# Latency trims at the phase boundaries of a hybrid HGRN2 and sparse-attention block: prologue order, query up-projection start, MLP transpose order, first mask position and split final store

A Trainium2 kernel in raw Bass, reviewed for correctness before it was run.

## The reference

~~~python
import math
import jax, jax.numpy as jnp
from jax import lax
import numpy as np
D_MODEL = 1024
BATCH = 1
SEQ = 512
DEPTH = 1
HG_HEADS = 4
HG_DIM = 128
HG_WIDTH = HG_HEADS * HG_DIM
HG_CHUNK = 64
AT_HEADS = 8
AT_KV_GROUPS = 2
AT_HEAD_DIM = 64
AT_WIDTH = AT_HEADS * AT_HEAD_DIM
AT_KV_WIDTH = AT_KV_GROUPS * AT_HEAD_DIM
Q_LORA = 256
IDX_HEADS = 8
IDX_DIM = 64
TOPK_MAX = 256
Q_BLOCK = 128
REL_BUCKETS = 32
REL_MAX_DIST = 128
D_FF = 4 * D_MODEL
EPS = 1e-6
IN_WIDTHS = (HG_WIDTH, HG_WIDTH, HG_WIDTH, HG_WIDTH,
             Q_LORA, AT_KV_WIDTH, AT_KV_WIDTH,
             IDX_DIM, IDX_HEADS,
             D_MODEL, D_MODEL)
IN_COLS = sum(IN_WIDTHS)
kernel_name = "hybrid_hgrn2_dsa_gated_block"
def _split_points():
    pts, acc = [], 0
    for w in IN_WIDTHS[:-1]:
        acc += w
        pts.append(acc)
    return tuple(pts)
def rms_norm(x, g):
    xf = x.astype(jnp.float32)
    y = xf * lax.rsqrt(jnp.mean(xf * xf, axis=-1, keepdims=True) + EPS)
    return (y * g.astype(jnp.float32)).astype(x.dtype)
def layer_norm(x, g, b):
    xf = x.astype(jnp.float32)
    mu = jnp.mean(xf, axis=-1, keepdims=True)
    var = jnp.mean(jnp.square(xf - mu), axis=-1, keepdims=True)
    y = (xf - mu) * lax.rsqrt(var + EPS)
    return (y * g.astype(jnp.float32) + b.astype(jnp.float32)).astype(x.dtype)
def hgrn2_lower_bounds(lb_logits):
    p = jax.nn.softmax(lb_logits.astype(jnp.float32), axis=0)
    return jnp.cumsum(p, axis=0)
def hgrn2_mixer(q, f_logit, i, lb):
    B, T, _ = q.shape
    C = HG_CHUNK
    n = T // C
    f = lb + (1.0 - lb) * jax.nn.sigmoid(f_logit.astype(jnp.float32))
    log_f = jnp.log(f)
    k = 1.0 - f
    def to_chunks(a):
        return a.astype(jnp.float32).reshape(B, n, C, HG_HEADS, HG_DIM).transpose(1, 0, 3, 2, 4)
    qc, kc, vc, gc = to_chunks(q), to_chunks(k), to_chunks(i), to_chunks(log_f)
    causal = jnp.tril(jnp.ones((C, C), dtype=bool))[:, :, None]
    def step(S, inp):
        qt, kt, vt, gt = inp
        b = jnp.cumsum(gt, axis=2)
        o_inter = jnp.einsum('bhtd,bhde->bhte', qt * jnp.exp(b), S)
        diff = b[:, :, :, None, :] - b[:, :, None, :, :]
        decay = jnp.exp(jnp.where(causal, diff, -jnp.inf))
        A = jnp.einsum('bhtd,bhsd,bhtsd->bhts', qt, kt, decay)
        o = o_inter + jnp.einsum('bhts,bhse->bhte', A, vt)
        b_last = b[:, :, -1:, :]
        S = jnp.exp(b_last[:, :, 0, :])[..., None] * S + \
            jnp.einsum('bhsd,bhse->bhde', kt * jnp.exp(b_last - b), vt)
        return S, o
    S0 = jnp.zeros((B, HG_HEADS, HG_DIM, HG_DIM), jnp.float32)
    _, o = lax.scan(step, S0, (qc, kc, vc, gc))
    return o.transpose(1, 0, 3, 2, 4).reshape(B, T, HG_WIDTH)
def t5_bucket(dist):
    max_exact = REL_BUCKETS // 2
    large = max_exact + (jnp.log(jnp.maximum(dist, 1).astype(jnp.float32) / max_exact)
                         / math.log(REL_MAX_DIST / max_exact)
                         * (REL_BUCKETS - max_exact)).astype(jnp.int32)
    large = jnp.minimum(large, REL_BUCKETS - 1)
    return jnp.where(dist < max_exact, dist, large)
def dsa_mixer(q, q_idx, w_idx, k, v, k_idx, rel_bias):
    B, T, _ = q.shape
    G, R, dh = AT_KV_GROUPS, AT_HEADS // AT_KV_GROUPS, AT_HEAD_DIM
    topk = min(TOPK_MAX, T // 4)
    nb = T // Q_BLOCK
    qb_all = q.reshape(B, nb, Q_BLOCK, G, R, dh).transpose(1, 0, 2, 3, 4, 5)
    qi_all = q_idx.reshape(B, nb, Q_BLOCK, IDX_HEADS, IDX_DIM).transpose(1, 0, 2, 3, 4)
    wi_all = w_idx.reshape(B, nb, Q_BLOCK, IDX_HEADS).transpose(1, 0, 2, 3)
    pos_all = jnp.arange(T, dtype=jnp.int32).reshape(nb, Q_BLOCK)
    key_pos = jnp.arange(T, dtype=jnp.int32)
    gather = jax.vmap(lambda a, ix: a[ix])
    def block(inp):
        qb, qib, wb, tpos = inp
        rel = jax.nn.relu(jnp.einsum('bqhd,bsd->bqhs', qib, k_idx).astype(jnp.float32) * (IDX_DIM ** -0.5))
        score = jnp.einsum('bqh,bqhs->bqs', wb.astype(jnp.float32) * (IDX_HEADS ** -0.5), rel)
        causal = key_pos[None, :] <= tpos[:, None]
        score = jnp.where(causal[None], score, -jnp.inf)
        _, idx = lax.top_k(score, topk)
        kg = gather(k, idx)
        vg = gather(v, idx)
        logits = jnp.einsum('bqgrd,bqkgd->bqgrk', qb, kg).astype(jnp.float32) * (dh ** -0.5)
        dist = tpos[None, :, None] - idx
        bias = rel_bias[t5_bucket(jnp.maximum(dist, 0))]
        bias = bias.reshape(B, Q_BLOCK, topk, G, R).transpose(0, 1, 3, 4, 2).astype(jnp.float32)
        valid = (dist >= 0)[:, :, None, None, :]
        logits = jnp.where(valid, logits + bias, -jnp.inf)
        p = jax.nn.softmax(logits, axis=-1).astype(v.dtype)
        o = jnp.einsum('bqgrk,bqkgd->bqgrd', p, vg)
        return o.reshape(B, Q_BLOCK, AT_WIDTH)
    out = lax.map(block, (qb_all, qi_all, wi_all, pos_all))
    return out.transpose(1, 0, 2, 3).reshape(B, T, AT_WIDTH)
def setup_inputs(seed: int = 0) -> dict:
    key = jax.random.key(seed)
    ks = jax.random.split(key, 20)
    f32 = jnp.float32
    def w(k, shape, fan_in):
        return jax.random.normal(k, shape, f32) * (fan_in ** -0.5)
    def gain(k, shape):
        return 1.0 + 0.02 * jax.random.normal(k, shape, f32)
    return {
        "x": jax.random.normal(ks[0], (BATCH, SEQ, D_MODEL), f32),
        "attn_norm_g": gain(ks[1], (DEPTH, D_MODEL)),
        "w_in": w(ks[2], (DEPTH, D_MODEL, IN_COLS), D_MODEL),
        "hgrn_lb_logits": jax.random.normal(ks[3], (DEPTH + 1, HG_WIDTH), f32),
        "hgrn_norm_g": gain(ks[4], (DEPTH, HG_WIDTH)),
        "w_up_hgrn": w(ks[5], (DEPTH, HG_WIDTH, D_MODEL), HG_WIDTH),
        "q_norm_g": gain(ks[6], (DEPTH, Q_LORA)),
        "w_uq": w(ks[7], (DEPTH, Q_LORA, AT_WIDTH), Q_LORA),
        "w_iq": w(ks[8], (DEPTH, Q_LORA, IDX_HEADS * IDX_DIM), Q_LORA),
        "idx_k_norm_g": gain(ks[9], (DEPTH, IDX_DIM)),
        "idx_k_norm_b": 0.02 * jax.random.normal(ks[10], (DEPTH, IDX_DIM), f32),
        "rel_bias": 0.5 * jax.random.normal(ks[11], (REL_BUCKETS, AT_HEADS), f32),
        "w_up_attn": w(ks[12], (DEPTH, AT_WIDTH, D_MODEL), AT_WIDTH),
        "w_o": w(ks[13], (DEPTH, D_MODEL, D_MODEL), D_MODEL),
        "mlp_norm_g": gain(ks[14], (DEPTH, D_MODEL)),
        "w_mlp_in": w(ks[15], (DEPTH, D_MODEL, D_FF), D_MODEL),
        "w_mlp_out": w(ks[16], (DEPTH, D_FF, D_MODEL), D_FF),
        "final_norm_g": gain(ks[17], (D_MODEL,)),
    }
def reference(x, attn_norm_g, w_in, hgrn_lb_logits, hgrn_norm_g, w_up_hgrn, q_norm_g, w_uq,
              w_iq, idx_k_norm_g, idx_k_norm_b, rel_bias, w_up_attn, w_o, mlp_norm_g,
              w_mlp_in, w_mlp_out, final_norm_g):
    B, T, _ = x.shape
    splits = _split_points()
    lbs = hgrn2_lower_bounds(hgrn_lb_logits)
    for l in range(DEPTH):
        h = rms_norm(x, attn_norm_g[l])
        proj = h @ w_in[l]
        (hq, hf, hi, hg, cq, ak, av, ik, iw, gate_a, gate_b) = jnp.split(proj, splits, axis=-1)
        oa = hgrn2_mixer(hq, hf, hi, lbs[l]).astype(x.dtype)
        oa = rms_norm(oa.reshape(B, T, HG_HEADS, HG_DIM),
                      hgrn_norm_g[l].reshape(HG_HEADS, HG_DIM)).reshape(B, T, HG_WIDTH)
        oa = oa * jax.nn.silu(hg)
        cq = rms_norm(cq, q_norm_g[l])
        aq = cq @ w_uq[l]
        iq = cq @ w_iq[l]
        ik = layer_norm(ik, idx_k_norm_g[l], idx_k_norm_b[l])
        ob = dsa_mixer(aq, iq, iw,
                       ak.reshape(B, T, AT_KV_GROUPS, AT_HEAD_DIM),
                       av.reshape(B, T, AT_KV_GROUPS, AT_HEAD_DIM),
                       ik, rel_bias)
        mix = jax.nn.sigmoid(gate_a) * (oa @ w_up_hgrn[l]) + jax.nn.sigmoid(gate_b) * (ob @ w_up_attn[l])
        x = x + mix @ w_o[l]
        hm = rms_norm(x, mlp_norm_g[l])
        x = x + jnp.square(jax.nn.relu(hm @ w_mlp_in[l])) @ w_mlp_out[l]
    return rms_norm(x, final_norm_g)
_drawn_inputs = setup_inputs
def setup_inputs(seed=0):
    import zlib
    import numpy as np
    out = dict(_drawn_inputs(seed))
    spreads = {}
    factors = {'hgrn_norm_g': 8.0,
     'q_norm_g': 6.429,
     'idx_k_norm_g': 6.682,
     'idx_k_norm_b': 7.197,
     'mlp_norm_g': 3.286,
     'final_norm_g': 2.863}
    for name, (base, spread) in spreads.items():
        noise = np.random.default_rng([zlib.crc32(name.encode()), seed]).standard_normal(out[name].shape)
        drawn = base * np.exp(spread * noise) if base else spread * noise
        out[name] = __import__('jax').numpy.asarray(drawn.astype(out[name].dtype))
    for name, factor in factors.items():
        out[name] = (out[name] * factor).astype(out[name].dtype)
    return out
~~~

## The kernel before

This version passed the check below.

Parts that the change does not touch are left out, as marked.

~~~python
from contextlib import ExitStack
import numpy as np
import concourse.bass as bass
from concourse import mybir
F32 = mybir.dt.float32
F32R = mybir.dt.float32r
I32 = mybir.dt.int32
ALU = mybir.AluOpType
ACT = mybir.ActivationFunctionType
AX = mybir.AxisListType
P = 128
T = 512
D = 1024
NT = T // P
KD_ = D // P
HG = 4
HGW = HG * P
C = P
LEVELS = 7
AH, DH = 8, 64
GR = 2
QL = 256
IH = 8
TOPK = 128
BUCKETS = 32
F = 4 * D
EPS = 1e-6
NEG = -1.0e30
FILL = -3.0e38
TAKEN = -3.4e38
SLAB = 1024
SLOTS = 4
AHEAD = 3
PLAN = ([("hf", j) for j in range(4)] + [("hq", j) for j in range(4)] + [("c0", j) for j in range(4)]
# ... lines 35 to 37 left out
NPLAN = len(PLAN)
FB = 512
NFB = F // FB
PER_FB = 8
NSLAB = NPLAN + NFB * PER_FB
AT_SLAB = {k: n for n, k in reversed(list(enumerate(PLAN)))}
K_IDENT, K_MASK, K_RESET, K_CAUSAL = 0, P, P + LEVELS * 64, P + LEVELS * 64 + T
K_FLIP = K_CAUSAL + P
K_COLS = K_FLIP + P
V_ATTN, V_MLP, V_Q, V_HG, V_LB0, V_LB1, V_IKG, V_IKB = 0, 8, 16, 18, 22, 26, 30, 31
V_COLS = 32
WIN = 2 * P
BT_LEN = P + WIN
def build(nc, x, slabs, vecs, consts, onehot, rel_bias, final_g, out):
    with ExitStack() as ctx:
# ... lines 53 to 56 left out
        def sem(name):
            return ctx.enter_context(nc.semaphore(name))
# ... lines 59 to 135 left out
        bank = [ctx.enter_context(nc.psum_tensor(f"bank{b}", [P, 512], F32)) for b in range(8)]
        scratch = nc.dram_tensor("bias_rows", [AH, BT_LEN], F32).ap()
# ... lines 138 to 150 left out
        S = {n: sem(n) for n in names.split()}
        SQ_X, SQ_CQ, SQ_HG, SQ_Y, SQ_F = 0, NT, 2 * NT, 2 * NT + 4 * HG, 3 * NT + 4 * HG
# ... lines 153 to 183 left out
        PRO = 1
        tiles = {n: v if v == "side" else [(b, u + PRO) for b, u in v] for n, v in tiles.items()}
        uses[4:8] = [PRO] * 4
        SIDEB = [4, 5, 6, 7]
# ... lines 188 to 196 left out
        NU = len(units)
        idx_units = [(i, h) for i in (1, 2, 3) for h in range(IH)]
        rounds = TOPK // 8
        def spread(steps, first, last):
            span = last - first + 1
            for q, s in enumerate(steps):
                side[first + q * span // len(steps)].append(s)
        def file(n, *steps):
            side[n].extend(steps)
        file(n_hf + 2, ("bias_rows",))
        file(n_hq, ("log", 0), ("log", 1))
        file(n_hq + 1, ("log", 2), ("log", 3))
        file(n_hq + 2, ("diff", 0))
        file(n_hq + 3, ("diff", 1))
        n_lv = n_hq + 4
        for l in range(LEVELS):
            file(n_lv + l, ("mul", l))
            if 2 <= l + 1 < LEVELS:
                file(n_lv + l, ("diff", l + 1))
            if l:
                file(n_lv + l, ("put", l - 1))
        L_DIAG = 2
        file(n_lv + L_DIAG, ("diag",))
        file(n_lv + L_DIAG + 1, ("dput",))
        n_de = n_lv + LEVELS
        file(n_de - 1, ("decay_k",))
        file(n_de, ("put", LEVELS - 1), ("use_k",), ("decay_q",))
        file(n_de + 1, ("use_q",))
        file(n_hi, ("ikT",))
        file(n_hi + 1, ("prep",))
        file(n_hi + 2, ("cqT",))
        file(n_hi + 3, ("kdT",))
        n_ch = n_hi + 4
        for c in range(NT):
            if c < NT - 1:
                file(n_ch + c, ("kT", c))
            if c < NT - 1:
                file(n_ch + c + 1, ("state", c))
            file(n_ch + c + 1, ("out", c))
        spread([("index", u, i, h) for u, (i, h) in enumerate(idx_units)], n_uq, n_hg + 3)
        file(n_hg + 3, ("bt", ))
        file(n_ga, *[("on", c) for c in range(NT)])
        spread([("flip", h) for h in range(AH // 2)], n_ga + 1, n_ga + 4)
        file(n_ga + 3, ("oaT",))
        spread([("attn", u) for u in range(NU + 3)], n_ga + 5, n_gb + 5)
        spread([("top", (1, 2), r_) for r_ in range(rounds)], n_hg + 3, n_ga + 5)
        file(n_ga + 4, ("mask", 0))
        file(n_ga + 6, ("mask", 1), ("mask", 2))
        spread([("top", (3,), r_) for r_ in range(rounds)], n_ga + 6, n_gb)
        file(n_gb, ("mask", 3))
        file(n_gb + 6, ("obT",))
        EARLY = (n_iq, n_uq, n_hg + 3)
        need = {"bias_rows": 1, "ikT": 1, "cqT": 2, "kdT": 3, "index": 1, "mul": 2, "diag": 4, "kT": 1, "out": 1, "state": 1,
                "oaT": 4, "flip": 1, "obT": 4}
        BK = {}
        top_at, n_top = {}, 0
        for n in range(NPLAN):
            if n == n_c1:
                c1_bank = nextb()
            for s in side[n]:
                if s[0] == "attn":
                    u = s[1]
                    BK[s] = (take(4 + u % 2) if u < NU else None, take(6) if 2 <= u <= NU + 1 else None,
                             take(7) if u >= 3 else None)
                elif s[0] in need:
                    BK[s] = [nextb() for _ in range(need[s[0]])]
                elif s[0] == "top":
                    for i in s[1]:
                        top_at[i, s[2]] = n_top
                        n_top += 1
        N_TOP = n_top
        mlp_bank = [(b, PRO + proj_use[b] if b < 4 else uses[b]) for b in range(8)]
        assert len({PRO + v for v in proj_use}) == 1
        MLP_K = [4, 5, 6, 7, 0, 1, 2, 3]
        MB = PRO + proj_use[0] + 1
        MB2 = [uses[4 + t] + 1 for t in range(NT)]
        by_count, seen = {}, 0
        for n, (kind, j) in enumerate(PLAN):
            if kind in ("c0", "hi", "hg", "wo") and j % 4 != 3:
                seen += 1
                by_count[n] = seen
        BY_COUNT = seen
        def used_up(n, it=None):
            if it is not None:
                m = n - NPLAN
                if m in (4, 6):
                    return slab_used, it * 2 + (BY_COUNT + m // 2 - 1)
                if m == 5:
                    return full[7], it + (MB2[3] + 1)
                if m in (-1, 7):
                    return full[3], it * 2 + (MB if m == -1 else MB + 2)
                return full[m], it * 2 + (MB + 1)
            if n in by_count:
                return slab_used, by_count[n]
            b, u = c1_bank if tiles[n] == "side" else tiles[n][-1]
            return full[b], u + 1
        def loop_blocks(eng, body):
            with eng.Fori(0, NFB - 1, 1) as it:
                body(it, False)
            body(NFB - 1, True)
        def W_of(i):
            return (i + 1) * P
        SC_OFF = [0, 128, 384, 768]
        def sc_of(i):
            return sc[:, SC_OFF[i]:SC_OFF[i] + W_of(i)]
        def heads_rows(h):
            return slice(64 * (h % 2), 64 * (h % 2) + 64)
        def slab_view(t, s, kt):
            return t[s][:, :].rearrange("p (k c) -> p k c", k=kt)
        hTh3 = hTh[:, :].rearrange("p (k t) -> p k t", k=KD_)
        hTl3 = hTl[:, :].rearrange("p (k t) -> p k t", k=KD_)
        cqh3 = cqh[:, :].rearrange("p (k t) -> p k t", k=2)
        cql3 = cql[:, :].rearrange("p (k t) -> p k t", k=2)
        oah3 = oah[:, :].rearrange("p (k t) -> p k t", k=HG)
        oal3 = oal[:, :].rearrange("p (k t) -> p k t", k=HG)
# ... lines 312 to 321 left out
        aq3 = aq[:, :].rearrange("p (j t) -> p j t", j=4)
        iq3 = iq[:, :].rearrange("p (j t) -> p j t", j=4)
        kdup3 = kdup[:, :].rearrange("p (g t) -> p g t", g=GR)
        y3 = y[:, :].rearrange("p (t c) -> p t c", t=NT)
        ys3 = ys[:, :].rearrange("p (t c) -> p t c", t=NT)
        xs3 = xs[:, :].rearrange("p (t c) -> p t c", t=NT)
        tha3 = tha[:, :].rearrange("p (m t) -> p m t", m=KD_)
# ... lines 329 to 339 left out
        x_t = x.rearrange("b (t p) d -> (b t) p d", p=P)
        out_t = out.rearrange("b (t p) d -> (b t) p d", p=P)
        block = ctx.enter_context(nc.Block())
        @block.sync
        def _(sp):
            sp.dma_start(ident, consts[:, K_IDENT:K_IDENT + P]).then_inc(ident_in, 16)
            for t in range(NT):
                sp.dma_start(xs3[:, t, :], x_t[t]).then_inc(x_in[t], 16)
            sp.dma_start(vec[:, :], vecs).then_inc(vec_in, 16)
            def load(n, dyn=None):
                s = n % SLOTS
                if n >= SLOTS:
                    sp.wait_ge(lo_done, n - SLOTS + 1 if dyn is None else dyn * PER_FB + (n - SLOTS + 1))
                sp.dma_start(raw[s][:, :], slabs[n] if dyn is None else
                             slabs[bass.ds(dyn * PER_FB + n, 1), :, :].rearrange("a p c -> (a p) c")
                             ).then_inc(raw_in[s], 16)
            for n in range(SLOTS):
                load(n)
            sp.dma_start(cst[:, P:K_COLS], consts[:, P:K_COLS]).then_inc(const_in, 16)
            sp.dma_start(oneh[:, :], onehot).then_inc(const_in, 16)
            sp.dma_start(rb[:, :], rel_bias).then_inc(const_in, 16)
            for n in range(SLOTS, NPLAN):
                load(n)
                if n == n_hf + 8:
                    for b, u in BK["bias_rows",]:
                        sp.wait_ge(free[b], u + 1)
                    sp.dma_start(scratch, rbias[:, :]).then_inc(S["scr_done"], 16)
            sp.wait_ge(S["mxl_done"], KD_)
            sp.dma_start(fg[:, :], final_g.partition_broadcast(P)).then_inc(fg_in, 16)
            with sp.Fori(0, NFB, 1) as it:
                for m in range(PER_FB):
                    load(NPLAN + m, it)
            for t in range(NT):
                sp.wait_ge(S["fin_done"], t + 1)
                sp.dma_start(out_t[t], ys3[:, t, :]).then_inc(out_done, 16)
            sp.wait_ge(out_done, 16 * NT)
        @block.gpsimd
        def _(pool):
            pg = [0]
            def chain(ins):
                pg[0] += 1
                ins.then_inc(S["pool_step"], 1)
                pool.wait_ge(S["pool_step"], pg[0])
            def rsqrt_mean(dst, src, n, width):
                chain(pool.tensor_scalar(dst, src, 1.0 / width, EPS, ALU.mult, ALU.add))
                return pool.tensor_tensor(dst, dst, mhalf[:, 0:n], ALU.pow)
            chain(pool.memset(mhalf, -0.5))
            pool.memset(hA[:, :], 0.0).then_inc(S["a_zero"], 1)
# ... lines 388 to 436 left out
            for t in range(NT):
                pool.wait_ge(S["sq_done"], SQ_F + NT + t + 1)
                c = slice(t, t + 1)
                chain(pool.tensor_tensor(ssf[:, c], ssf[:, c], ssg[:, c], ALU.add))
                rsqrt_mean(rsf[:, c], ssf[:, c], 1, D).then_inc(S["rf_done"], 1)
        @block.scalar
        def _(act):
            def hi(n, it=None):
                s = n % SLOTS
                arrived = 16 * (n // SLOTS + 1)
                act.wait_ge(raw_in[s], arrived if it is None else it * (16 * PER_FB // SLOTS) + arrived)
                if n >= SLOTS:
                    act.wait_ge(*used_up(n - SLOTS, it))
                act.copy(whi[s][:, :], raw[s][:, :]).then_inc(hi_done, 1)
            def wait_full(bu):
                act.wait_ge(full[bu[0]], bu[1] + 1)
# ... lines 453 to 455 left out
                    act.wait_ge(S["sq_done"], squares[0])
                squares[0] += 1
                act.activation(junk[:, 0:width], src, ACT.Square, accum_out=acc).then_inc(S["sq_done"], 1)
            for t in range(NT):
                act.wait_ge(x_in[t], 16)
                square(xs3[:, t, :], D, ssx[:, t:t + 1])
            hi(0)
            act.wait_ge(vec_in, 16)
            for k in range(KD_):
                act.wait_ge(full[k], 1)
                act.activation(hTh3[:, k, :], bank[k][:, :], ACT.Copy,
                               scale=vec[:, V_ATTN + k:V_ATTN + k + 1]).then_inc(S["hTh_done"], 1)
            act.wait_ge(S["lbd_done"], 1)
            act.activation(lb, lbd, ACT.Sigmoid).then_inc(S["lbs_done"], 1)
            for n in range(1, AHEAD):
                hi(n)
            def copy_out(dst, bu, signal, **kw):
                wait_full(bu)
                act.activation(dst, bank[bu[0]][:, :], kw.pop("func", ACT.Copy), **kw).then_inc(S[signal], 1)
            def evict(n):
                kind, j = PLAN[n]
                if kind == "c0" and j == 3:
                    for t in range(NT):
                        b, u = tiles[n][t]
                        wait_full((b, u))
                        act.activation(c03[:, t, :], bank[b][:, :], ACT.Copy).then_inc(free[b], 1)
                    for t in range(NT):
                        b, u = tiles[n][t]
# ... lines 484 to 489 left out
                if kind == "hf":
                    b, u = tiles[n][0]
                    wait_full((b, u))
                    act.activation(hF[:, j * T:(j + 1) * T], bank[b][:, :], ACT.Sigmoid).then_inc(free[b], 1)
                if kind == "iq":
                    for q, (b, u) in enumerate(tiles[n]):
                        wait_full((b, u))
                        act.activation(iq3[:, q, :], bank[b][:, :], ACT.Copy).then_inc(free[b], 1)
                if kind == "hq":
                    b, u = tiles[n][0]
                    wait_full((b, u))
                    act.activation(hQ[:, j * T:(j + 1) * T], bank[b][:, :], ACT.Copy).then_inc(free[b], 1)
                if kind == "hi" and j == 3:
                    wait_full(BK["kdT",][2])
                    for t, (b, u) in enumerate(tiles[n]):
                        wait_full((b, u))
                        act.activation(hV3[:, t, :], bank[b][:, :], ACT.Copy).then_inc(free[b], 1)
# ... lines 507 to 510 left out
                if kind == "ga":
                    b, u = tiles[n][0]
                    wait_full((b, u))
                    if j == 0:
                        act.wait_ge(S["acc_done"], len(idx_units))
                        act.wait_ge(S["scr_done"], 16)
                    act.activation(tha3[:, j, :], bank[b][:, :], ACT.Tanh, scale=0.5).then_inc(free[b], 1)
# ... lines 518 to 521 left out
                if kind == "ub":
# ... lines 523 to 526 left out
                    if j == 3:
                        act.dma_start(y3[:, :, :], x.rearrange("b (t p) d -> p (b t) d", p=P)).then_inc(y_in, 16)
            def do_side(s):
                k = s[0]
# ... lines 531 to 644 left out
            for t in range(NT):
                act.wait_ge(free[4 + t], MB2[t] + NFB)
                square(y3[:, t, 0:512], 512, ssf[:, t:t + 1])
            for t in range(NT):
                act.wait_ge(free[t], MB + 2 * NFB)
                square(y3[:, t, 512:D], 512, ssg[:, t:t + 1])
        @block.vector
        def _(dve):
            def lo(n, it=None):
                s = n % SLOTS
                dve.wait_ge(hi_done, n + 1 if it is None else it * PER_FB + (n + 1))
                dve.tensor_tensor(wlo[s][:, :], raw[s][:, :], whi[s][:, :].bitcast(F32),
                                  ALU.subtract).then_inc(lo_done, 1)
            def wait_full(bu):
                dve.wait_ge(full[bu[0]], bu[1] + 1)
            for t in range(NT):
                dve.wait_ge(S["rs_done"], t + 1)
                dve.tensor_scalar(xs3[:, t, :], xs3[:, t, :], rsx[:, t:t + 1], None,
                                  ALU.mult).then_inc(S["xn_done"], 1)
            lo(0)
            dve.wait_ge(vec_in, 16)
            dve.tensor_tensor(lbd, vec[:, V_LB0:V_LB0 + 4], vec[:, V_LB1:V_LB1 + 4],
                              ALU.subtract).then_inc(S["lbd_done"], 1)
            dve.tensor_scalar(ghg, vec[:, V_HG:V_HG + 4], 0.5, None, ALU.mult).then_inc(S["ghg_done"], 1)
            def lo_scaled(dst, bu, scale, hi_ap, hi_sem, val):
                dve.wait_ge(S[hi_sem], val)
                dve.scalar_tensor_tensor(out=dst, in0=bank[bu[0]][:, :], scalar=scale, in1=hi_ap.bitcast(F32),
                                         op0=ALU.mult, op1=ALU.subtract).then_inc(free[bu[0]], 1)
            for k in range(KD_):
                lo_scaled(hTl3[:, k, :], (k, 0), vec[:, V_ATTN + k:V_ATTN + k + 1], hTh3[:, k, :], "hTh_done", k + 1)
            dve.wait_ge(S["lbs_done"], 1)
            dve.tensor_scalar(oml, lb, -1.0, 1.0, ALU.mult, ALU.add).then_inc(S["lb_done"], 1)
            for n in range(1, AHEAD):
                lo(n)
            def evict(n):
                kind, j = PLAN[n]
                if kind == "hf":
                    b, u = tiles[n][0]
                    f, k = hF[:, j * T:(j + 1) * T], hK[:, j * T:(j + 1) * T]
                    dve.wait_ge(free[b], u + 1)
                    dve.wait_ge(S["lb_done"], 1)
                    dve.tensor_scalar(f, f, oml[:, j:j + 1], lb[:, j:j + 1], ALU.mult, ALU.add).then_inc(S["f_done"], 1)
                    dve.wait_ge(S["f_done"], j + 1)
                    dve.tensor_scalar(k, f, -1.0, 1.0, ALU.mult, ALU.add).then_inc(S["k_done"], 1)
                if kind == "uq":
                    for q, (b, u) in enumerate(tiles[n]):
                        wait_full((b, u))
                        dve.tensor_scalar(aq3[:, q, :], bank[b][:, :], DH ** -0.5, None, ALU.mult).then_inc(free[b], 1)
                if kind == "hg" and j == 3:
                    for t, (b, u) in enumerate(tiles[n]):
                        dve.wait_ge(S["th_done"], t + 1)
                        dve.scalar_tensor_tensor(out=hSG3[:, t, :], in0=hSG3[:, t, :], scalar=1.0, in1=bank[b][:, :],
                                                 op0=ALU.add, op1=ALU.mult).then_inc(free[b], 1)
                if kind == "ua":
                    for q, (b, u) in enumerate(tiles[n]):
                        m = 2 * j + q
                        wait_full((b, u))
                        gb, gu = tiles[n_ga + m][0]
                        dve.wait_ge(free[gb], gu + 1)
                        dve.scalar_tensor_tensor(out=tha3[:, m, :], in0=tha3[:, m, :], scalar=1.0, in1=bank[b][:, :],
                                                 op0=ALU.add, op1=ALU.mult).then_inc(free[b], 1)
                if kind == "ub":
                    for q, (b, u) in enumerate(tiles[n]):
                        m = 2 * j + q
                        wait_full((b, u))
                        gb, gu = tiles[n_gb + m][0]
                        dve.wait_ge(free[gb], gu + 1)
                        dve.scalar_tensor_tensor(out=thb3[:, m, :], in0=thb3[:, m, :], scalar=1.0, in1=bank[b][:, :],
                                                 op0=ALU.add, op1=ALU.mult).then_inc(free[b], 1)
                    for q, (b, u) in enumerate(tiles[n]):
                        m = 2 * j + q
                        dve.wait_ge(free[b], u + 1)
# ... lines 717 to 722 left out
                if kind == "wo" and j % 4 == 3:
                    half = j // 4
                    if half == 0:
                        dve.wait_ge(y_in, 16)
                    for t, (b, u) in enumerate(tiles[n]):
                        wait_full((b, u))
                        yy = y3[:, t, half * 512:(half + 1) * 512]
                        dve.scalar_tensor_tensor(out=yy, in0=bank[b][:, :], scalar=0.5, in1=yy,
                                                 op0=ALU.mult, op1=ALU.add).then_inc(free[b], 1)
            def do_side(s):
                k = s[0]
                if k == "bias_rows":
                    for q, (w0, w1) in enumerate(((0, BT_LEN),)):
                        b, u = BK[s][q]
                        wait_full((b, u))
                        dve.tensor_copy(rbias[:, w0:w1], bank[b][0:AH, 0:w1 - w0]).then_inc(free[b], 1)
                if k == "prep":
                    dve.wait_ge(S["rq_done"], 1)
                    for t in range(NT):
                        q = c03[:, t, 0:QL]
                        dve.tensor_scalar(q, q, rsq[:, t:t + 1], None, ALU.mult).then_inc(S["cqn_done"], 1)
                    b, u = BK["ikT",][0]
                    dve.wait_ge(free[b], u + 1)
                    dve.tensor_scalar(wix.rearrange("p (t h) -> p t h", t=NT), iks3[:, :, DH:DH + IH],
                                      IH ** -0.5, None, ALU.mult).then_inc(S["wix_done"], 1)
                    for t in range(NT):
                        dve.bn_stats(bst[:, 6 * t:6 * t + 6], iks3[:, t, 0:DH]).then_inc(S["stat_done"], 1)
                    for t in range(NT):
# ... lines 751 to 753 left out
                    for t in range(NT):
                        dve.tensor_scalar(ikn4[:, t], iks3[:, t, 0:DH].unsqueeze(1).to_broadcast([P, 2, DH]),
                                          mv[:, 2 * t:2 * t + 1], rik[:, t:t + 1], ALU.subtract,
                                          ALU.mult).then_inc(S["ikn_done"], 1)
                if k == "cqT":
                    for q in range(2):
                        lo_scaled(cql3[:, q, :], BK[s][q], vec[:, V_Q + q:V_Q + q + 1], cqh3[:, q, :], "cqh_done", q + 1)
                if k == "kdT":
                    b, u = BK[s][2]
# ... lines 763 to 765 left out
                if k == "index":
# ... lines 767 to 771 left out
                    if h == 0:
                        dve.tensor_scalar(sc_of(i), r_, w, None, ALU.mult).then_inc(S["acc_done"], 1)
                    else:
                        dve.wait_ge(S["acc_done"], u)
                        dve.scalar_tensor_tensor(out=sc_of(i), in0=r_, scalar=w, in1=sc_of(i), op0=ALU.mult,
# ... lines 777 to 802 left out
                if k == "diff":
                    l = s[1]
                    B, H = 2 << l, 1 << l
# ... lines 806 to 813 left out
                if k == "mul":
                    l = s[1]
                    B, H = 2 << l, 1 << l
# ... lines 817 to 826 left out
                if k == "put":
                    l = s[1]
                    B, H = 2 << l, 1 << l
# ... lines 830 to 833 left out
                    for q, bu in enumerate(BK["mul", l]):
# ... lines 835 to 840 left out
                        src = bank[bu[0]][:, :].rearrange("p (u n h) -> p u n h", u=8, h=H)
                        dve.copy_predicated(dst, mask, src).then_inc(free[bu[0]], 1)
                if k == "dput":
                    mask = ident.unsqueeze(1).to_broadcast([P, 4, C]).bitcast(I32)
# ... lines 845 to 921 left out
            for n in range(NPLAN):
                first = [s for s in side[n] if s[0] in ("mul", "put")]
                for s in first:
                    do_side(s)
                lo(n + AHEAD)
                if n in EARLY:
                    evict(n)
                for s in side[n]:
                    if s not in first:
                        do_side(s)
                if n not in EARLY:
                    evict(n)
            for q, k in enumerate(MLP_K):
                lo_scaled(hTl3[:, k, :], mlp_bank[k], vec[:, V_MLP + k:V_MLP + k + 1], hTh3[:, k, :], "hTh_done",
                          KD_ + q + 1)
            def final(t):
                dve.wait_ge(S["rf_done"], t + 1)
                dve.scalar_tensor_tensor(out=ys3[:, t, :], in0=y3[:, t, :], scalar=rsf[:, t:t + 1], in1=fg[:, :],
                                         op0=ALU.mult, op1=ALU.mult).then_inc(S["fin_done"], 1)
            def block_(it, last):
                for m in range(PER_FB):
                    if not (last and m + AHEAD >= PER_FB):
                        lo(NPLAN + m + AHEAD, it)
                    if m < 4:
                        dve.wait_ge(free[m], it * 2 + (MB + 1))
                        if m:
                            dve.wait_ge(S["hl_done"], it * 4 + m)
                        dve.tensor_tensor(hv[m % 2][:, :], rt[m % 2][:, :], rt[m % 2][:, :],
                                          ALU.mult).then_inc(S["hv_done"], 1)
                        dve.wait_ge(S["hh_done"], it * 4 + (m + 1))
                        dve.tensor_tensor(hl3[:, m, :], hv[m % 2][:, :], hh3[:, m, :].bitcast(F32),
                                          ALU.subtract).then_inc(S["hl_done"], 1)
                    if m in (5, 7):
# ... lines 955 to 957 left out
                        for t in range(NT):
                            if half == 0:
                                b = 4 + t
                                dve.wait_ge(full[b], it + (MB2[t] + 1))
                            else:
                                b = t
                                dve.wait_ge(full[b], it * 2 + (MB + 2))
                            yy = y3[:, t, half * 512:(half + 1) * 512]
                            dve.scalar_tensor_tensor(out=yy, in0=bank[b][:, :], scalar=r2y[:, t:t + 1], in1=yy,
                                                     op0=ALU.mult, op1=ALU.add).then_inc(free[b], 1)
# ... lines 968 to 974 left out
        def _(pe):
# ... lines 976 to 994 left out
            def token_slab(n, hi_, lo_, ts, k0, first, last):
# ... lines 996 to 1007 left out
                return ins
            def feature_tile(bu, hi_, lo_, wh, wl, kt, c0, split_of=None):
                b = bu[0]
                wait_free(bu)
                for k in range(kt):
                    if split_of is not None:
                        pe.wait_ge(free[split_of[k][0]], split_of[k][1] + 1)
                    ins = three(bank[b][:, :], wh[:, k, c0:c0 + P], wl[:, k, c0:c0 + P], hi_[:, k, :], lo_[:, k, :],
                                k == 0, k == kt - 1)
                return ins.then_inc(full[b], 1)
            def mms(n):
                kind, j = PLAN[n]
                s = n % SLOTS
                pe.wait_ge(lo_done, n + 1)
                if kind in ("c0", "hi", "hg"):
                    ins = token_slab(n, hTh3, hTl3, tiles[n], 2 * j, j == 0, j == 3)
                elif kind == "c1":
                    b, u = c1_bank
                    wait_free(c1_bank)
                    wh = whi[s][:, 0:KD_ * (DH + IH)].rearrange("p (k c) -> p k c", k=KD_)
                    wl = wlo[s][:, 0:KD_ * (DH + IH)].rearrange("p (k c) -> p k c", k=KD_)
                    for k in range(KD_):
                        ins = three(bank[b][0:DH + IH, :], wh[:, k, :], wl[:, k, :], hTh3[:, k, :], hTl3[:, k, :],
                                    k == 0, k == KD_ - 1)
                    ins.then_inc(full[b], 1)
                elif kind in ("hf", "hq", "ga", "gb"):
                    ins = feature_tile(tiles[n][0], hTh3, hTl3, slab_view(whi, s, KD_), slab_view(wlo, s, KD_), KD_, 0,
                                       [(k, 0) for k in range(KD_)] if n == 0 else None)
                elif kind in ("iq", "uq"):
                    if kind == "iq":
                        for b, u in BK["cqT",]:
                            pe.wait_ge(free[b], u + 1)
                    for q in range(4):
                        ins = feature_tile(tiles[n][q], cqh3, cql3, slab_view(whi, s, 2), slab_view(wlo, s, 2), 2, q * P)
                elif kind in ("ua", "ub"):
                    h_, l_ = (oah3, oal3) if kind == "ua" else (obh3, obl3)
                    split_of = BK["oaT" if kind == "ua" else "obT",] if j == 0 else None
                    for q in range(2):
                        ins = feature_tile(tiles[n][q], h_, l_, slab_view(whi, s, 4), slab_view(wlo, s, 4), 4, q * P,
                                           split_of if q == 0 else None)
                elif kind == "wo":
                    if j < 4:
                        pe.wait_ge(S["mxl_done"], 2 * j + 2)
                    ins = token_slab(n, mxh3, mxl3, tiles[n], 2 * (j % 4), j % 4 == 0, j % 4 == 3)
                if n in by_count:
                    ins.then_inc(slab_used, 1)
            def do_side(s):
                k = s[0]
                if k == "bias_rows":
                    pe.wait_ge(const_in, 48)
                    for q, (w0, w1) in enumerate(((0, BT_LEN),)):
                        b, u = BK[s][q]
                        wait_free((b, u))
                        pe.matmul(bank[b][0:AH, 0:w1 - w0], rb[:, :], oneh[:, w0:w1], start=True,
                                  stop=True).then_inc(full[b], 1)
                if k == "ikT":
                    b, u = BK[s][0]
                    pe.wait_ge(free[c1_bank[0]], c1_bank[1] + 1)
                    wait_free((b, u))
                    w = DH + IH
                    for t in range(NT):
                        ins = pe.transpose(bank[b][:, t * w:(t + 1) * w], ikT[:, t * P:(t + 1) * P], ident[0:w, 0:w])
                    ins.then_inc(full[b], 1)
                if k == "cqT":
                    pe.wait_ge(S["cqn_done"], NT)
                    for q in range(2):
                        transposes(BK[s][q], [c03[:, t, q * P:(q + 1) * P] for t in range(NT)])
# ... lines 1075 to 1080 left out
                if k == "index":
# ... lines 1082 to 1091 left out
                    pe.matmul(bank[b][:, 0:W_of(i)], iq3[r_, h // 2, i * P:(i + 1) * P], ikd[r_, 0:W_of(i)],
                              start=True, stop=True).then_inc(full[b], 1)
                if k == "mul":
                    l = s[1]
                    B, H = 2 << l, 1 << l
# ... lines 1097 to 1154 left out
                if k == "flip":
# ... lines 1156 to 1158 left out
                    wait_free((b, u))
                    pe.matmul(bank[b][:, :], flip, bt[:, 512 * h:512 * h + 512], start=True, stop=True).then_inc(full[b], 1)
                if k == "attn":
                    u = s[1]
                    bq, btp, bv = BK[s]
                    if u < NU:
# ... lines 1165 to 1174 left out
                        pe.matmul(bank[bq[0]][:, 0:W_of(i)], aq3[r_, h // 2, i * P:(i + 1) * P],
                                  kdup3[r_, h // 4, 0:W_of(i)], start=True, stop=True).then_inc(full[bq[0]], 1)
                    if btp is not None:
                        v = u - 2
# ... lines 1179 to 1189 left out
                            ins = pe.matmul(bank[7][:, 0:DH], et[v % 2][:, q * P:(q + 1) * P],
                                            c03[:, q, QL + GR * DH + g * DH:QL + GR * DH + (g + 1) * DH],
                                            start=q == 0, stop=q == i)
                        ins.then_inc(full[7], 1)
                if k == "obT":
                    pe.wait_ge(free[7], BK["attn", NU + 2][2][1] + 1)
                    for q in range(4):
                        transposes(BK[s][q], [ob3[:, t, q * P:(q + 1) * P] for t in range(NT)])
            for n in range(NPLAN):
                mms(n)
                for s in side[n]:
                    do_side(s)
            for k in MLP_K[0:4]:
                wait_free(mlp_bank[k])
            for t in range(NT):
                b, u = tiles[n_wo + 7][t]
                pe.wait_ge(free[b], u + 1)
                for k in MLP_K[0:4]:
                    ins = pe.transpose(bank[k][:, t * P:(t + 1) * P], y3[:, t, k * P:(k + 1) * P], ident)
                    if t == NT - 1:
                        ins.then_inc(full[k], 1)
            for k in MLP_K[4:8]:
                transposes(mlp_bank[k], [y3[:, t, k * P:(k + 1) * P] for t in range(NT)])
            def block_(it, last):
                for m in range(PER_FB):
                    n = NPLAN + m
                    s = n % SLOTS
                    pe.wait_ge(lo_done, it * PER_FB + (n + 1))
                    if m < 4:
                        wh, wl = slab_view(whi, s, KD_), slab_view(wlo, s, KD_)
                        pe.wait_ge(free[m], it * 2 + MB)
                        for q, k in enumerate(MLP_K):
                            if m == 0:
                                pe.wait_ge(free[k], mlp_bank[k][1] + 1)
                            ins = three(bank[m][:, :], wh[:, k, :], wl[:, k, :], hTh3[:, k, :], hTl3[:, k, :],
                                        q == 0, q == KD_ - 1)
                        ins.then_inc(full[m], 1)
                    else:
                        wh, wl = slab_view(whi, s, 2), slab_view(wlo, s, 2)
                        first, k0 = m % 2 == 0, 2 * (m % 2)
                        for t in range(NT):
                            for kk in range(2):
                                k = k0 + kk
                                if m < 6 and t == 0:
                                    pe.wait_ge(S["hl_done"], it * 4 + (k + 1))
                                b = 4 + t if m < 6 else t
                                if first and kk == 0:
                                    pe.wait_ge(free[b], it + MB2[t] if m < 6 else it * 2 + (MB + 1))
                                ins = three(bank[b][:, :], hh3[:, k, t * P:(t + 1) * P], hl3[:, k, t * P:(t + 1) * P],
                                            wh[:, kk, :], wl[:, kk, :], first and kk == 0, k == 3)
# ... lines 1240 to 1264 left out
def kernel(x, attn_norm_g, w_in, hgrn_lb_logits, hgrn_norm_g, w_up_hgrn, q_norm_g, w_uq, w_iq, idx_k_norm_g,
# ... lines 1266 to 1268 left out
    A = np.ascontiguousarray
# ... lines 1270 to 1310 left out
    args = [nc.dram_tensor(n, a.shape, mybir.dt.from_np(a.dtype), kind="ExternalInput").ap() for n, a in arrays.items()]
    out = nc.dram_tensor("out", (1, T, D), F32, kind="ExternalOutput").ap()
# ... lines 1313 to 1316 left out
~~~

## The change

The change shortens waits where one phase hands over to the next. The second weight slab is split before the lower-bound arithmetic, the index-query projection starts once the first half of the normalised latent is ready, and bank 0 joins the transposes issued as each token tile of the residual arrives, so the first MLP matmul can start sooner. The first attention mask is built earlier, and the last output tile is scaled and stored in two halves so that its store overlaps the remaining work. The one-trip loops around the bias-row matmul are also removed.

~~~diff
--- before.py
+++ after.py
@@ -239,9 +239,9 @@
         spread([("flip", h) for h in range(AH // 2)], n_ga + 1, n_ga + 4)
         file(n_ga + 3, ("oaT",))
         spread([("attn", u) for u in range(NU + 3)], n_ga + 5, n_gb + 5)
         spread([("top", (1, 2), r_) for r_ in range(rounds)], n_hg + 3, n_ga + 5)
-        file(n_ga + 4, ("mask", 0))
+        file(n_ga, ("mask", 0))
         file(n_ga + 6, ("mask", 1), ("mask", 2))
         spread([("top", (3,), r_) for r_ in range(rounds)], n_ga + 6, n_gb)
         file(n_gb, ("mask", 3))
         file(n_gb + 6, ("obT",))
@@ -266,9 +266,9 @@
                         n_top += 1
         N_TOP = n_top
         mlp_bank = [(b, PRO + proj_use[b] if b < 4 else uses[b]) for b in range(8)]
         assert len({PRO + v for v in proj_use}) == 1
-        MLP_K = [4, 5, 6, 7, 0, 1, 2, 3]
+        MLP_K = [4, 0, 5, 6, 7, 1, 2, 3]
         MB = PRO + proj_use[0] + 1
         MB2 = [uses[4 + t] + 1 for t in range(NT)]
         by_count, seen = {}, 0
         for n, (kind, j) in enumerate(PLAN):
@@ -293,8 +293,9 @@
         def loop_blocks(eng, body):
             with eng.Fori(0, NFB - 1, 1) as it:
                 body(it, False)
             body(NFB - 1, True)
+        OUT_PARTS = [[slice(0, D)]] * (NT - 1) + [[slice(0, D // 2), slice(D // 2, D)]]
         def W_of(i):
             return (i + 1) * P
         SC_OFF = [0, 128, 384, 768]
         def sc_of(i):
@@ -368,12 +369,13 @@
             sp.dma_start(fg[:, :], final_g.partition_broadcast(P)).then_inc(fg_in, 16)
             with sp.Fori(0, NFB, 1) as it:
                 for m in range(PER_FB):
                     load(NPLAN + m, it)
-            for t in range(NT):
-                sp.wait_ge(S["fin_done"], t + 1)
-                sp.dma_start(out_t[t], ys3[:, t, :]).then_inc(out_done, 16)
-            sp.wait_ge(out_done, 16 * NT)
+            parts_out = [(t, c) for t in range(NT) for c in OUT_PARTS[t]]
+            for q, (t, c) in enumerate(parts_out):
+                sp.wait_ge(S["fin_done"], q + 1)
+                sp.dma_start(out_t[t][:, c], ys3[:, t, c]).then_inc(out_done, 16)
+            sp.wait_ge(out_done, 16 * len(parts_out))
         @block.gpsimd
         def _(pool):
             pg = [0]
             def chain(ins):
@@ -464,12 +466,12 @@
             for k in range(KD_):
                 act.wait_ge(full[k], 1)
                 act.activation(hTh3[:, k, :], bank[k][:, :], ACT.Copy,
                                scale=vec[:, V_ATTN + k:V_ATTN + k + 1]).then_inc(S["hTh_done"], 1)
+            hi(1)
             act.wait_ge(S["lbd_done"], 1)
             act.activation(lb, lbd, ACT.Sigmoid).then_inc(S["lbs_done"], 1)
-            for n in range(1, AHEAD):
-                hi(n)
+            hi(2)
             def copy_out(dst, bu, signal, **kw):
                 wait_full(bu)
                 act.activation(dst, bank[bu[0]][:, :], kw.pop("func", ACT.Copy), **kw).then_inc(S[signal], 1)
             def evict(n):
@@ -671,12 +673,12 @@
                 dve.scalar_tensor_tensor(out=dst, in0=bank[bu[0]][:, :], scalar=scale, in1=hi_ap.bitcast(F32),
                                          op0=ALU.mult, op1=ALU.subtract).then_inc(free[bu[0]], 1)
             for k in range(KD_):
                 lo_scaled(hTl3[:, k, :], (k, 0), vec[:, V_ATTN + k:V_ATTN + k + 1], hTh3[:, k, :], "hTh_done", k + 1)
+            lo(1)
             dve.wait_ge(S["lbs_done"], 1)
             dve.tensor_scalar(oml, lb, -1.0, 1.0, ALU.mult, ALU.add).then_inc(S["lb_done"], 1)
-            for n in range(1, AHEAD):
-                lo(n)
+            lo(2)
             def evict(n):
                 kind, j = PLAN[n]
                 if kind == "hf":
                     b, u = tiles[n][0]
@@ -731,12 +733,11 @@
                                                  op0=ALU.mult, op1=ALU.add).then_inc(free[b], 1)
             def do_side(s):
                 k = s[0]
                 if k == "bias_rows":
-                    for q, (w0, w1) in enumerate(((0, BT_LEN),)):
-                        b, u = BK[s][q]
-                        wait_full((b, u))
-                        dve.tensor_copy(rbias[:, w0:w1], bank[b][0:AH, 0:w1 - w0]).then_inc(free[b], 1)
+                    b, u = BK[s][0]
+                    wait_full((b, u))
+                    dve.tensor_copy(rbias[:, :], bank[b][0:AH, 0:BT_LEN]).then_inc(free[b], 1)
                 if k == "prep":
                     dve.wait_ge(S["rq_done"], 1)
                     for t in range(NT):
                         q = c03[:, t, 0:QL]
@@ -935,10 +936,11 @@
                 lo_scaled(hTl3[:, k, :], mlp_bank[k], vec[:, V_MLP + k:V_MLP + k + 1], hTh3[:, k, :], "hTh_done",
                           KD_ + q + 1)
             def final(t):
                 dve.wait_ge(S["rf_done"], t + 1)
-                dve.scalar_tensor_tensor(out=ys3[:, t, :], in0=y3[:, t, :], scalar=rsf[:, t:t + 1], in1=fg[:, :],
-                                         op0=ALU.mult, op1=ALU.mult).then_inc(S["fin_done"], 1)
+                for c in OUT_PARTS[t]:
+                    dve.scalar_tensor_tensor(out=ys3[:, t, c], in0=y3[:, t, c], scalar=rsf[:, t:t + 1], in1=fg[:, c],
+                                             op0=ALU.mult, op1=ALU.mult).then_inc(S["fin_done"], 1)
             def block_(it, last):
                 for m in range(PER_FB):
                     if not (last and m + AHEAD >= PER_FB):
                         lo(NPLAN + m + AHEAD, it)
@@ -1033,13 +1035,12 @@
                 elif kind in ("hf", "hq", "ga", "gb"):
                     ins = feature_tile(tiles[n][0], hTh3, hTl3, slab_view(whi, s, KD_), slab_view(wlo, s, KD_), KD_, 0,
                                        [(k, 0) for k in range(KD_)] if n == 0 else None)
                 elif kind in ("iq", "uq"):
-                    if kind == "iq":
-                        for b, u in BK["cqT",]:
-                            pe.wait_ge(free[b], u + 1)
+                    split_of = BK["cqT",] if kind == "iq" else None
                     for q in range(4):
-                        ins = feature_tile(tiles[n][q], cqh3, cql3, slab_view(whi, s, 2), slab_view(wlo, s, 2), 2, q * P)
+                        ins = feature_tile(tiles[n][q], cqh3, cql3, slab_view(whi, s, 2), slab_view(wlo, s, 2), 2, q * P,
+                                           split_of if q == 0 else None)
                 elif kind in ("ua", "ub"):
                     h_, l_ = (oah3, oal3) if kind == "ua" else (obh3, obl3)
                     split_of = BK["oaT" if kind == "ua" else "obT",] if j == 0 else None
                     for q in range(2):
@@ -1054,13 +1055,11 @@
             def do_side(s):
                 k = s[0]
                 if k == "bias_rows":
                     pe.wait_ge(const_in, 48)
-                    for q, (w0, w1) in enumerate(((0, BT_LEN),)):
-                        b, u = BK[s][q]
-                        wait_free((b, u))
-                        pe.matmul(bank[b][0:AH, 0:w1 - w0], rb[:, :], oneh[:, w0:w1], start=True,
-                                  stop=True).then_inc(full[b], 1)
+                    b, u = BK[s][0]
+                    wait_free((b, u))
+                    pe.matmul(bank[b][0:AH, 0:BT_LEN], rb[:, :], oneh[:, :], start=True, stop=True).then_inc(full[b], 1)
                 if k == "ikT":
                     b, u = BK[s][0]
                     pe.wait_ge(free[c1_bank[0]], c1_bank[1] + 1)
                     wait_free((b, u))
@@ -1198,18 +1197,18 @@
             for n in range(NPLAN):
                 mms(n)
                 for s in side[n]:
                     do_side(s)
-            for k in MLP_K[0:4]:
+            for k in MLP_K[0:5]:
                 wait_free(mlp_bank[k])
             for t in range(NT):
                 b, u = tiles[n_wo + 7][t]
                 pe.wait_ge(free[b], u + 1)
-                for k in MLP_K[0:4]:
+                for k in MLP_K[0:5]:
                     ins = pe.transpose(bank[k][:, t * P:(t + 1) * P], y3[:, t, k * P:(k + 1) * P], ident)
                     if t == NT - 1:
                         ins.then_inc(full[k], 1)
-            for k in MLP_K[4:8]:
+            for k in MLP_K[5:8]:
                 transposes(mlp_bank[k], [y3[:, t, k * P:(k + 1) * P] for t in range(NT)])
             def block_(it, last):
                 for m in range(PER_FB):
                     n = NPLAN + m
~~~

## The check

The check is the build for the chip, then a run in the instruction-level simulator with its race detector on. The run must end, and the outputs must be finite and agree with the reference within bounds. The ways it can end:

A. it passes
B. a data race: two accesses to the same memory (SBUF, PSUM or DRAM) that nothing orders, a PSUM bank conflict among them
C. a semaphore race: a wait that different increments can meet, or an increment or clear that is not ordered with a wait and can change what the wait sees
D. deadlock or hang: instructions wait on each other for ever, whether the build finds the cycle, the simulator stops, or the run times out
E. NaN or inf turns up in an output or on the way
F. wrong values: finite, but they differ from the reference by more than the check allows
G. a read of memory that was never written or still holds another tile's data, or an access out of bounds
H. the build refuses the kernel: no space, an operand or instruction that the hardware rules do not allow, or a check of the builder such as low-precision accumulation
I. the chip stops the program with an error

## The review, before the run

**MLP transpose order (`MLP_K = [4, 0, 5, 6, 7, 1, 2, 3]`).**
- The slices `MLP_K[0:5]` and `MLP_K[5:8]` cover 4, 0, 5, 6, 7 and then 1, 2, 3, so each bank is filled once.
- Bank 0 last held a `wo` tile. `wait_free(mlp_bank[0])` waits for every earlier use of it to be evicted. DVE evicts from fills PE has already signalled, so no cycle forms.
- `y3[:, t, 0:128]` is now read inside the `t` loop. It was written at `wo` j=3. PE already waited for those evictions before refilling the four banks for half 1, and `free[b], u + 1` covers half 1.
- Four transposes share bank 0 by columns. The Trainium skill's PSUM page says a starting write clears status bits, not data, so earlier columns survive. Banks 4 to 7 already relied on this.
- DVE waits `KD_ + q + 1` while walking `MLP_K`. This is right if the unseen ACT loop also walks `MLP_K`; the old permuted order already needed that.
- `used_up` for m=-1 reads `full[3] >= MB` as "all transposes issued". Bank 3 is still last, so slab `NPLAN-1` is finished by then.
- In the first MLP block, `free[0] >= MB` now comes second instead of fifth. DVE gives that increment only after ACT's copy of bank 0, so PE overwrites nothing live. `mlp_bank[0][1] + 1` equals `MB`.

**Split final store.**
- `OUT_PARTS` holds 1+1+1+2 = 5 pieces. `final` gives 5 increments of `fin_done`, and SP waits 1 to 5 in the same order.
- The total is `16 * len(parts_out)` = 80, matching five DMAs at 16 each. It is the only wait on `out_done` shown, and it needs the full sum, so increments from different DMAs cannot satisfy it early.
- The halves of `ys3[:, 3, :]` are disjoint, so DVE writes the second while the first is read. `fg[:, c]` and `out_t[t][:, c]` have matching shapes.

**Prologue.**
- ACT runs `hi(0)`, the hTh copies, `hi(1)`, the sigmoid, `hi(2)`. `hi_done` still counts slabs in order.
- DVE issues `lbd` before the `lo_scaled` loop, and `lo(1)` needs `hi_done >= 2`, which ACT gives before waiting on `lbd_done`. No cycle forms.
- Slots 1 and 2 are in their first use and need no reuse guard. `lo_done` stays in order for PE.

**Index-query projection.**
- `BK["cqT",]` has two entries and `kt` is 2, so `split_of[k]` is in range.
- Tile q=0 waits for both halves before its end. Tiles 1 to 3 and `uq` follow on the same queue.
- `free` follows the DVE write of `cql`, which itself waited on `cqh_done`. Pausing inside the accumulation is safe, since the projection bank differs from the transpose banks.

**Bias rows.**
- The loop had one trip, 0 to `BT_LEN` = 384, within a 512-column bank.
- `rbias[:, :]` is already stored whole to `scratch` of `[AH, BT_LEN]`. `oneh[:, :]` must be 384 wide, which a one-hot table of that length would be.

**Least trusted: `file(n_ga, ("mask", 0))`.**
- The body of `mask` is not shown, and the step now precedes `oaT` and the flips. A destination sharing storage with the HGRN output would race.
- Against that, `SC_OFF` reserves columns 0 to 127 for block 0, which no `index` unit writes. This suggests the mask lands in `sc_of(0)`.
- Columns 128 upward of `sc` are live from `n_uq`, so the tensor is unlikely to alias anything in use at `n_ga`.
- Block 0 has no `top` steps to wait for. The masks still run 0, 1, 2, 3, and mask 0 already sat among the `top` rounds, so counters keep their order. `mask` is absent from `need`, so bank allocation does not move.

**Numerics.** Only the summation order over the eight k tiles changes.

Chances: A 0.85, B 0.05, C 0.01, D 0.03, E 0.005, F 0.03, G 0.01, H 0.01, I 0.005.

Forecast: A

## The result

The version passed the check.

## Which parts matter

Each of these was run through the same check:

- the change without its part at lines 735 to 940 (from `for q, (w0, w1) in enumerate(((0, BT_LEN),)):`) of the kernel before: deadlocked ("DeadlockException: Deadlock detected! / simulate(): machine quiescent with 5 timeline(s) still parked — deadlock: /   core 0 I-332: parked on SemWait { wait: SyncWait { sync_type: semaphore, id: 182, ant_name: Some("fin_done"), wait_mode: sem_ge_imm, wait_value: Some(5), wait_reg: None }, receive_overhead_ns: 0 }")
- the change without its part at lines 1037 to 1062 (from `if kind == "iq":`) of the kernel before: passed the check

## Why

The version passed. The left-out runs bear directly on two places. The rest is reading, and part of it leans on lines that are left out.

**Split final store.** DVE's `final` now loops over `for c in OUT_PARTS[t]`, giving 1+1+1+2 = 5 increments of `fin_done`. SP, later in the data flow, walks the same table and waits `fin_done` for `q + 1`, that is 1 to 5, before each store.

One left-out run decides how tightly the two are tied. With the DVE side put back (and DVE's one-trip bias-row loop with it), `final` signals once per tile, four in all. SP's first four waits are met, its fifth is not, and the run ended with `fin_done` parked at `wait_value: Some(5)`. The message counts five parked timelines and prints one; what the other four waited for is not shown.

The opposite slip would be to keep `t + 1` on SP. The second half of tile 3 would then be stored at `fin_done` 4, when only the first half is known to be written (not run). The closing wait also had to grow, from 64 to `16 * len(parts_out)` = 80. A stale 64 would let SP finish before all five stores are known to have landed (not run).

**MLP transposes.** Bank 0 joins the group filled tile by tile. `wait_free(mlp_bank[k])` for `MLP_K[0:5]` comes before the first transpose, and `pe.wait_ge(free[b], u + 1)` precedes each tile's reads of `y3`. The second loop takes `MLP_K[5:8]`, so each of the eight banks is filled once. Leaving that slice at `[4:8]` would have filled bank 7 twice (not run).

DVE reads the banks in `MLP_K` order while counting `KD_ + q + 1`. The matching ACT loop is left out; it must walk the same list. Bank 3 stays last, which keeps the `full[3]` count in `used_up` meaning that all transposes have been issued. The MLP's first matmul group writes bank 0, and `pe.wait_ge(free[m], it * 2 + MB)` holds it until DVE has finished with the transposes there.

**Index-query projection.** `feature_tile` waits on `free` of `split_of[k]` before it uses latent half k. DVE gives that increment from `lo_scaled`, after waiting on `cqh_done`, so both the high and the low part are ready. Only the first tile carries the waits; the later ones follow on PE's queue.

The second left-out run put back the two waits in front, and the bias-row loop on PE with them. It passed too. So the finer placement is not needed for correctness here, and the choice between the two placements is a matter of timing. Dropping the wait altogether was not tried.

**Prologue.** DVE signals `lbd_done` before its `lo_scaled` loop and before `lo(1)`. ACT runs `hi(1)` before it waits on `lbd_done`. Thus `lo(1)`, needing `hi_done` 2, waits on nothing that waits on it. Had DVE's `lbd` subtraction been moved behind `lo(2)`, ACT would sit at `lbd_done` before its sigmoid while DVE sat at `lbs_done`, which that sigmoid gives, a deadlock (not run).

**First mask.** `file(n_ga, ("mask", 0))` still follows the index units, which end at `n_hg + 3`, and precedes attention, which starts at `n_ga + 5`. Masks keep their order 0 to 3, and `mask` takes no bank from `need`. Its body is left out, so which storage it writes cannot be read off; the clean run with the race detector settles that nothing was caught there.

The mask move, the prologue and the bank order were not left out one at a time.

## On a chip

The pass shows order and values, not that the trims save time. The Trainium skill's page on DMA gives each transfer a roughly fixed cost of about 2 µs, mostly completion latency, so whether cutting the last store in two pays is left open for a run on a chip; nothing shown measures it.

## The review in hindsight

The forecast was right. The deciding step was the count of the split store: "5 pieces", "SP waits 1 to 5 in the same order", and 80 on `out_done`. The left-out run confirmed that this agreement carries the part, since four producer increments left SP parked at exactly 5.

The reading of the index-query waits also held, though the run without that part passed as well, so the pass does not depend on the change there.

The least trusted place, the first mask, was rested on what `SC_OFF` suggests, and the review marked it as unseen. One real gap is that "PE already waited for those evictions before refilling the four banks for half 1" takes the bank assignment of the `wo` tiles for granted. A firmer ground was shown: DVE evicts half 0 before half 1 in its own queue, and PE waits on `free[b], u + 1` for half 1.

## What to carry to other kernels

When a store or a scaling step is cut into pieces, recount the semaphore on both sides: the increments given, each value waited for, and the final total. Here the waiter was split and, in one run, the producer was not; the run stopped at the first wait beyond the old count. Driving both sides from one table, as `OUT_PARTS` does, keeps the counts equal; the order of the pieces still has to match. A wait moved closer to its use may be timing only. A pass with the old wait put back shows that the old place works too, not that the new one is safe, so check that each use still comes after its wait.
